# A change to a kernel

A Trainium2 kernel in Tile for eight cores. Each change is traced through the code before it is run; then its result is given, and at the end why.

## The inputs

From the reference program:

~~~python
D_MODEL = 1024
BATCH = 1
SEQ = 512
DEPTH = 1
CHUNK = 64
GMLP_GROUPS = 8
GMLP_GROUP_DIM = 64
GMLP_WIDTH = GMLP_GROUPS * GMLP_GROUP_DIM
GMLP_BLOCK = 128
DIFF_HEADS = 8
DIFF_QK_DIM = 64
DIFF_V_DIM = 2 * DIFF_QK_DIM
DIFF_QK_WIDTH = DIFF_HEADS * 2 * DIFF_QK_DIM
DIFF_WIDTH = DIFF_HEADS * DIFF_V_DIM
Q_BLOCK = 128
N_GROUPS = 4
EXPERTS_PER_GROUP = 8
N_EXPERTS = N_GROUPS * EXPERTS_PER_GROUP
EXPERT_TOPK = 2
EXPERT_HIDDEN = 512
DISPATCH_BLOCK = 256
ALPHA = (2.0 * DEPTH) ** 0.25
BETA = (8.0 * DEPTH) ** -0.25
LN_EPS = 1e-5
RMS_EPS = 1e-5
OFF_U = 0
OFF_V = OFF_U + GMLP_WIDTH
OFF_Q = OFF_V + GMLP_WIDTH
OFF_K = OFF_Q + DIFF_QK_WIDTH
OFF_VAL = OFF_K + DIFF_QK_WIDTH
OFF_GA = OFF_VAL + DIFF_WIDTH
OFF_GB = OFF_GA + D_MODEL
IN_WIDTH = OFF_GB + D_MODEL
kernel_name = 'hybrid_gmlp_diffattn_hmoe_deepnorm'
~~~

The reference program's inputs, by name, type and shape, before any split over the cores:

~~~text
x: bfloat16 [1, 512, 1024]
w_in: bfloat16 [1, 1024, 6144]
b_in: bfloat16 [1, 6144]
sg_ln_g: bfloat16 [1, 512]
sg_ln_b: bfloat16 [1, 512]
sg_w: bfloat16 [1, 8, 128, 128]
sg_b: bfloat16 [1, 8, 128]
w_branch_a: bfloat16 [1, 512, 1024]
lam_q1: bfloat16 [1, 64]
lam_k1: bfloat16 [1, 64]
lam_q2: bfloat16 [1, 64]
lam_k2: bfloat16 [1, 64]
subln_g: bfloat16 [1, 128]
w_branch_b: bfloat16 [1, 1024, 1024]
w_out: bfloat16 [1, 1024, 1024]
ln1_g: bfloat16 [1, 1024]
ln1_b: bfloat16 [1, 1024]
w_group: bfloat16 [1, 1024, 4]
b_group: bfloat16 [1, 4]
w_expert: bfloat16 [1, 1024, 32]
b_expert: bfloat16 [1, 32]
w_gate: bfloat16 [1, 32, 1024, 512]
w_up: bfloat16 [1, 32, 1024, 512]
w_down: bfloat16 [1, 32, 512, 1024]
ln2_g: bfloat16 [1, 1024]
ln2_b: bfloat16 [1, 1024]
~~~

## The kernel

This version passes the check below. Parts that the changes do not touch are left out, as marked.

~~~python
import math
from contextlib import ExitStack
import numpy as np
import concourse.bass as bass
import concourse.tile as tile
from concourse import mybir
BF = mybir.dt.bfloat16
F32 = mybir.dt.float32
AF = mybir.ActivationFunctionType
OP = mybir.AluOpType
AX = mybir.AxisListType
GROUPS = [list(range(8))]
ALPHA = 2.0 ** 0.25
ALL8 = ("core_a", "core_b", "hbm")
CAP = 64
def input_shard_spec():
    return {
        "sg_ln_g": (None, ALL8),
        "sg_ln_b": (None, ALL8),
        "sg_w": (None, ALL8, None, None),
        "sg_b": (None, ALL8, None),
        "w_gate": (None, ALL8, None, None),
        "w_up": (None, ALL8, None, None),
        "w_down": (None, ALL8, None, None),
    }
def _split(v):
    import ml_dtypes
    hi = float(np.float32(v).astype(ml_dtypes.bfloat16))
    return hi, float(np.float32(v - hi).astype(ml_dtypes.bfloat16))
def _consts():
# ... lines 31 to 36 left out
    iota = np.tile(np.arange(1, 65, dtype=np.float32), (128, 1))
    sel2 = np.zeros((128, 128), np.float32)
    sel2[0, 0:64] = 1.0
    sel2[1, 64:128] = 1.0
    cb = np.concatenate([upper, sel.reshape(128, 256), iota, sel2], axis=1)
    half = (p[:, None] % 64 == p[None, :] % 64).astype(np.float32) * 0.5
    diag = np.zeros((8, 128, 128), np.float32)
    alibi = np.zeros((8, 2, 512), np.float32)
    kk = np.arange(512)
    for h in range(8):
# ... lines 47 to 50 left out
        alibi[h, 1] = slope * (kk % 64)
    return ident, cb, half, diag, alibi
def kernel(tc, ins, outs):
    nc = tc.nc
    import ml_dtypes
    id_np, cb_np, half_np, diag_np, alibi_np = _consts()
    bf = ml_dtypes.bfloat16
    cb_d = nc.inline_tensor(cb_np.astype(bf), name="cb")
    id_d = nc.inline_tensor(id_np.astype(bf), name="idm")
    half_d = nc.inline_tensor(half_np.astype(np.float32), name="halfm")
    diag_d = nc.inline_tensor(diag_np.astype(bf), name="diagm")
    alibi_d = nc.inline_tensor(alibi_np.astype(bf), name="alibim")
    x, w_in, b_in = ins["x"], ins["w_in"], ins["b_in"]
    dep = mybir.DependencyInfo(mybir.DependencyClass.Sync, mybir.DependencyReason.DATA)
    with tc.sbuf_pool(name="sb", bufs=1) as sb, tc.sbuf_pool(name="wk", bufs=2) as wk, tc.psum_pool(
        name="ps", bufs=1
    ) as ps:
        def gbank(name):
            return ps.tile([128, 512], F32, name=name, tag="g", bufs=6)
        def tbank(name):
            return ps.tile([128, 1024], BF, name=name, tag="tp", bufs=2)
        ident = sb.tile([128, 128], BF, name="ident")
        xt = sb.tile([128, 4, 1024], BF, name="xt", tag="sA")
# ... lines 74 to 78 left out
        ones = sb.tile([128, 128], BF, name="ones")
        nc.vector.memset(ones[:], 1.0)
        ones = ones[:]
        actw = sb.tile([128, 2], F32, name="actw")
# ... lines 83 to 86 left out
        wgt = sb.tile([128, 8, 256], BF, name="wgt", tag="sD")
        wqk = sb.tile([128, 8, 2, 128], BF, name="wqk", tag="sE")
        wvv = sb.tile([128, 8, 192], BF, name="wvv", tag="sF")
        wu = sb.tile([128, 8, 128], BF, name="wu", tag="sG")
# ... lines 91 to 98 left out
        brow = sb.tile([1, 832], BF, name="brow")
# ... lines 100 to 107 left out
        qT = [sb.tile([66, 512], BF, name=f"qT{c}") for c in range(2)]
        kT = [sb.tile([66, 512], BF, name=f"kT{c}") for c in range(2)]
# ... lines 110 to 112 left out
        rows = sb.tile([1, 704], BF, name="rows")
        roff = {}
        off = 0
        for n, ap in (
            ("lam_q1", ins["lam_q1"][:, :]), ("lam_k1", ins["lam_k1"][:, :]),
            ("lam_q2", ins["lam_q2"][:, :]), ("lam_k2", ins["lam_k2"][:, :]),
            ("sg_ln_g", ins["sg_ln_g"][:, :]), ("sg_ln_b", ins["sg_ln_b"][:, :]),
            ("sg_b", ins["sg_b"][0]), ("subln_g", ins["subln_g"][:, :]),
            ("b_group", ins["b_group"][:, :]), ("b_expert", ins["b_expert"][:, :]),
        ):
            w = ap.shape[1]
            eng = nc.sync if n in ("sg_b", "b_group", "b_expert") else nc.gpsimd
            eng.dma_start(out=rows[:, off : off + w], in_=ap)
            roff[n] = (off, off + w)
            off += w
        def row(a, b=None):
            return rows[:, roff[a][0] : roff[b or a][1]]
        sgw = sb.tile([128, 128], BF, name="sgw")
        nc.sync.dma_start(out=sgw[:], in_=ins["sg_w"][0, 0])
        diag = sb.tile([128, 128], BF, name="diag")
        nc.sync.dma_start(out=diag[:], in_=diag_d[bass.ds(pid, 1), :, :].rearrange("a p c -> (a p) c"))
        wa = sb.tile([128, 4, 1024], BF, name="wa", tag="sC")
        wb = sb.tile([128, 8, 1024], BF, name="wb", tag="sH")
        wo = sb.tile([128, 8, 1024], BF, name="wo", tag="sI")
        cb = sb.tile([128, 576], BF, name="cbt")
        upper, iota1, sel2 = cb[:, 0:128], cb[:, 384:448], cb[0:2, 448:576]
        lnr = sb.tile([2, 4, 512], BF, name="lnr")
        xs = sb.tile([128, 512], BF, name="xs")
        wr = sb.tile([128, 8, 36], BF, name="wr")
        halfm = sb.tile([128, 128], F32, name="halfmt")
        DEPTH = 6
        queue = []
        def load(out, in_):
            d = nc.sync.dma_start(out=out, in_=in_)
            if len(queue) >= DEPTH:
                tc.add_manual_dep(d.ins, queue[-DEPTH].ins.name, dep, reason="order")
            queue.append(d)
        LN = ("ln1_g", "ln1_b", "ln2_g", "ln2_b")
        for j in range(4):
            load(out=wa[:, j, :], in_=ins["w_branch_a"][0][j * 128 : j * 128 + 128, :])
        nc.sync.dma_start(out=cb[:], in_=cb_d[:, :])
        for j, n in enumerate(LN):
            nc.sync.dma_start(out=lnr[:, j, :], in_=ins[n][0].rearrange("(h c) -> h c", h=2))
        for hf in range(2):
            nc.sync.dma_start(
                out=xs[hf * 64 : hf * 64 + 64, :], in_=x[0][bass.ds(pid * 64, 64), hf * 512 : hf * 512 + 512]
            )
        for t, n in ((wb, "w_branch_b"), (wo, "w_out")):
            for j in range(16):
                k, c = j // 2, slice(j % 2 * 512, j % 2 * 512 + 512)
                load(out=t[:, k, c], in_=ins[n][0][k * 128 : k * 128 + 128, c])
        nc.sync.dma_start(out=wr[:, :, 0:4], in_=ins["w_group"][0].rearrange("(k p) c -> p k c", p=128))
        nc.sync.dma_start(out=wr[:, :, 4:36], in_=ins["w_expert"][0].rearrange("(k p) c -> p k c", p=128))
        nc.sync.dma_start(out=halfm[:], in_=half_d[:, :])
        wg_t = [sb.tile([128, 8, 512], BF, name=f"wg{e}") for e in range(4)]
        wu_t = [sb.tile([128, 8, 512], BF, name=f"wu{e}") for e in range(2)]
        wd_t = [sb.tile([128, 4, 1024], BF, name=f"wd{e}") for e in range(2)]
        def load_k(t, n, e):
            for k in range(8):
                load(out=t[:, k, :], in_=ins[n][0, e, k * 128 : k * 128 + 128, :])
        def load_n(t, e, n):
            c = slice(n * 512, n * 512 + 512)
            for k in range(4):
                load(out=t[:, k, c], in_=ins["w_down"][0, e, k * 128 : k * 128 + 128, c])
        for e in range(2):
            load_k(wg_t[e], "w_gate", e)
            load_k(wu_t[e], "w_up", e)
        for e in range(2, 4):
            load_k(wg_t[e], "w_gate", e)
        sta = sb.tile([128, 8, 8], F32, name="sta")
        tgr = sb.tile([128, 8, 2, 64], BF, name="tgr")
        sgr = sb.tile([128, 8, 64], BF, name="sgr")
        otr = sb.tile([128, 8, 64], BF, name="otr")
        stack = ExitStack()
        cc = stack.enter_context(
            tc.collective(replica_groups=GROUPS, shared_outs=[sta[:], tgr[:], sgr[:], otr[:]], sems=4)
        )
        mhalf = sb.tile([128, 4], F32, name="mhalf")
        nc.vector.memset(mhalf[:], -0.5)
        epsr = sb.tile([128, 2], F32, name="epsr")
# ... lines 193 to 195 left out
        def warm(n, data, gate=None):
            bank = gbank("warm")
            for j in range(n):
                mm = nc.tensor.matmul(bank[:, 0 : data.shape[1]], ones, data, start=True, stop=True)
                if j == 0 and gate is not None:
                    tc.add_manual_dep(mm.ins, gate.ins.name, dep, reason="order")
        warm(22, ones)
        xT = sb.tile([128, 8, 512], BF, name="xT", tag="sB")
        for i in range(4):
# ... lines 205 to 208 left out
            x_ins = nc.vector.tensor_copy(out=xT[:, 0:4, i * 128 : i * 128 + 128], in_=tpv[:, 0:4, :])
            nc.scalar.copy(out=xT[:, 4:8, i * 128 : i * 128 + 128], in_=tpv[:, 4:8, :])
        val = sb.tile([128, 4, 128], BF, name="val")
        vg = sb.tile([128, 4, 64], F32, name="vg")
        def vals(i2):
            g = gbank(f"vv{i2}")
            for i in (2 * i2, 2 * i2 + 1):
                dst = g[:, (i % 2) * 192 : (i % 2) * 192 + 192]
                for k in range(8):
                    nc.tensor.matmul(
                        dst, xT[:, k, i * 128 : i * 128 + 128], wvv[:, k, :], start=k == 0, stop=False
                    )
                nc.tensor.matmul(dst, ones[0:1, :], brow[:, 512:704], start=False, stop=True)
            gv = g[:, 0:384].rearrange("p (i c) -> p i c", i=2)
            nc.scalar.activation(vg[:, 2 * i2 : 2 * i2 + 2, :], gv[:, :, 128:192], AF.Gelu)
            nc.vector.tensor_copy(out=val[:, 2 * i2 : 2 * i2 + 2, :], in_=gv[:, :, 0:128])
        vals(0)
        vals(1)
        with tc.issue_after(x_ins.ins):
            nc.vector.tensor_copy(out=brow[:, 768:832], in_=brow[:, 704:768])
            nc.vector.tensor_copy(out=wu[:, :, 64:128], in_=wu[:, :, 0:64])
        bcp = gbank("bcp")
        for j, off in enumerate((0, 128, 256, 384, 704)):
            nc.tensor.matmul(bcp[:, j : j + 1], brow[:, off : off + 128], ones[0:1, 0:1], start=True, stop=True)
        bcol = sb.tile([128, 5], F32, name="bcol")
        nc.vector.tensor_copy(out=bcol[:], in_=bcp[:, 0:5])
        bsc = sb.tile([128, 4], F32, name="bsc")
# ... lines 236 to 240 left out
        uT = sb.tile([128, 512], BF, name="uT")
# ... lines 242 to 245 left out
        lng = sb.tile([128, 2, 64], F32, name="lng")
        nc.scalar.copy(out=lng[:].rearrange("p a c -> p (a c)"), in_=mis[:, 128:256])
        st = sb.tile([128, 2, 4], F32, name="st")
        vsq = sb.tile([128, 4, 64], F32, name="vsq")
        nc.vector.tensor_reduce(out=st[:, 0, :], in_=vg[:], axis=AX.X, op=OP.add)
        nc.gpsimd.tensor_tensor(out=vsq[:], in0=vg[:], in1=vg[:], op=OP.mult)
        nc.vector.tensor_reduce(out=st[:, 1, :], in_=vsq[:], axis=AX.X, op=OP.add)
        inc = cc.remote_dma_broadcast_einops(
            sta[:], st[:].rearrange("p a b -> p (a b)"), remote_sem=cc.sems[0], repeat="R p f -> S p R f"
        )
        cc.wait_inc(cc.sems[0], inc, acquire=[sta[:]])
        lp = sb.tile([1, 2, 64], F32, name="lp")
        lv = row("lam_q1", "lam_k2").rearrange("a (x y c) -> a x y c", x=2, y=2)
        with tc.issue_after(x_ins.ins):
            nc.vector.tensor_tensor(out=lp[:], in0=lv[:, :, 0, :], in1=lv[:, :, 1, :], op=OP.mult)
        le = sb.tile([1, 4], F32, name="le")
        nc.vector.tensor_reduce(out=le[:, 0:2], in_=lp[:], axis=AX.X, op=OP.add)
        with tc.issue_after(u_ins.ins):
            nc.scalar.activation(le[:, 2:4], le[:, 0:2], AF.Exp)
        lr = sb.tile([1, 1], F32, name="lr")
        onef = sb.tile([1, 128], F32, name="onef")
        nc.vector.memset(onef[:], 1.0)
        sm = sb.tile([128, 8], F32, name="sm")
        nc.vector.tensor_reduce(out=sm[:], in_=sta[:].rearrange("p r f -> p f r"), axis=AX.X, op=OP.add)
        mu = sb.tile([128, 4], F32, name="mu")
        nc.vector.tensor_scalar(out=mu[:], in0=sm[:, 0:4], scalar1=1.0 / 512, scalar2=None, op0=OP.mult)
        mu2 = sb.tile([128, 4], F32, name="mu2")
        nc.vector.tensor_tensor(out=mu2[:], in0=mu[:], in1=mu[:], op=OP.mult)
        vr = sb.tile([128, 4], F32, name="vr")
# ... lines 275 to 277 left out
        rs = sb.tile([128, 4], F32, name="rs")
        nc.vector.tensor_scalar(out=vr[:], in0=vr[:], scalar1=1e-5, scalar2=None, op0=OP.add)
        nc.gpsimd.tensor_tensor(out=rs[:], in0=vr[:], in1=mhalf[:, 0:4], op=OP.pow)
        vn = sb.tile([128, 4, 64], F32, name="vn")
# ... lines 282 to 286 left out
        for j in range(2):
# ... lines 288 to 290 left out
            for c in range(2):
                pc = slice(c * 64, c * 64 + 64)
                if j == 0:
                    nc.scalar.activation(qT[c][0:64, :], g[pc, :], AF.Identity, bias=bsc[pc, 2:3], scale=0.125)
                elif c == 1:
                    nc.scalar.activation(kT[c][0:64, :], g[pc, :], AF.Identity, bias=bcol[pc, 3:4])
                else:
                    with tc.issue_after(vn_ins.ins):
                        k_ins = nc.vector.tensor_scalar(
                            out=kT[c][0:64, :], in0=g[pc, :], scalar1=bcol[pc, 3:4], scalar2=None, op0=OP.add
                        )
        with tc.issue_after(k_ins.ins):
            nc.vector.scalar_tensor_tensor(
                out=lr[:], in0=le[:, 3:4], scalar=-lam_init, in1=le[:, 2:3], op0=OP.add, op1=OP.subtract
            )
        swp = tbank("swp")
        swT = sb.tile([128, 128], BF, name="swT")
        with tc.issue_after(qk_ins.ins):
            nc.tensor.transpose(swp[:, 0:128], sgw[:], ident)
        with tc.issue_after(k_ins.ins):
            nc.vector.tensor_copy(out=swT[:], in_=swp[:, 0:128])
            nc.vector.memset(swT[64:128, 0:64], 0.0)
        mis2 = gbank("mis2")
        nc.tensor.matmul(mis2[:, 0:1], onef[:], lr[:], start=True, stop=True)
        nlam = sb.tile([128, 1], F32, name="nlam")
        with tc.issue_after(k_ins.ins):
            nc.vector.tensor_copy(out=nlam[:], in_=mis2[:, 0:1])
        subc = sb.tile([128, 1], F32, name="subc")
        nc.vector.tensor_scalar(out=subc[:], in0=mis[:, 0:1], scalar1=1.0 - lam_init, scalar2=None, op0=OP.mult)
        vn1 = sb.tile([128, 4, 64], F32, name="vn1")
# ... lines 321 to 323 left out
        vn2 = sb.tile([128, 4, 2, 64], BF, name="vn2")
# ... lines 325 to 328 left out
        def scores(i):
            nk = (i + 1) * 128
            nm = sb.tile([128, 2], F32, name=f"nm{i}")
            l = sb.tile([128, 2], F32, name=f"l{i}")
# ... lines 333 to 337 left out
            for c in range(2):
                nc.tensor.matmul(sp[c], qT[c][:, i * 128 : nk], kT[c][:, 0:nk], start=True, stop=False)
                nc.tensor.matmul(sp[c][:, i * 128 : nk], ident, diag[:], start=False, stop=True)
                if i > 1:
                    nc.vector.tensor_reduce(out=nm[:, c : c + 1], in_=sp[c], axis=AX.X, op=OP.max, negate=True)
            if i < 2:
                nc.vector.tensor_reduce(out=nm[:], in_=s2, axis=AX.X, op=OP.max, negate=True)
            es = []
            for c in range(2):
                e = sb.tile([128, nk], BF, name=f"e{i}{c}")
# ... lines 348 to 350 left out
        def weights(i, es, l):
            nk = (i + 1) * 128
            r = sb.tile([128, 2], F32, name=f"r{i}")
            nc.vector.reciprocal(r[:], l[:])
            dg = wk.tile([128, 2, 128], BF, name="dg")
# ... lines 356 to 366 left out
            ats = wk.tile([128, 512], BF, name="ats")
            if i % 2:
                nc.vector.tensor_copy(out=ats[:, 0:nk], in_=at[:, 0:nk])
            else:
                nc.scalar.copy(out=ats[:, 0:nk], in_=at[:, 0:nk])
            return ats
        oT = sb.tile([128, 512], BF, name="oT")
        def values(i, ats):
# ... lines 375 to 380 left out
            ms = sb.tile([128, 1], F32, name=f"ms{i}")
            osq = wk.tile([128, 128], F32, name="osq")
            nc.scalar.activation(osq[:], o[:, 0:128], AF.Square, scale=128.0 ** -0.5, accum_out=ms[:])
            rr = sb.tile([128, 1], F32, name=f"rr{i}")
            nc.gpsimd.tensor_scalar(out=ms[:], in0=ms[:], scalar1=1e-5, scalar2=None, op0=OP.add)
            nc.gpsimd.tensor_tensor(out=rr[:], in0=ms[:], in1=mhalf[:, 0:1], op=OP.pow)
            return o, rr
        def finish(i, o, rr):
            on = wk.tile([128, 128], BF, name="on")
            nc.vector.tensor_scalar(out=on[:], in0=o[:, 0:128], scalar1=rr[:], scalar2=None, op0=OP.mult)
            otp = tbank(f"otp{i}")
            nc.tensor.transpose(otp[:, 0:128], on[:], ident)
            nc.vector.tensor_scalar(
                out=oT[:, i * 128 : i * 128 + 128], in0=otp[:, 0:128], scalar1=subc[:], scalar2=None, op0=OP.mult
            )
        tg = sb.tile([128, 2, 512], BF, name="tg")
        def gates():
            for j in range(2):
                g = gbank(f"gt{j}")
                for k in range(8):
                    nc.tensor.matmul(
                        g[:], wgt[:, k, j * 128 : j * 128 + 128], xT[:, k, :], start=k == 0, stop=k == 7
                    )
                    if k == 7:
                        nc.scalar.activation(tg[:, j, :], g[:], AF.Tanh, bias=bsc[:, j : j + 1], scale=0.5)
                    yield
        gate_steps = gates()
        def gate(n):
            for _ in range(n):
                next(gate_steps, None)
# ... lines 411 to 430 left out
        finish(2, *ov2)
        inc = 0
        for j in range(2):
            inc += cc.remote_dma_broadcast_einops(
                tgr[:, :, j, :], tg[:, j, :], remote_sem=cc.sems[1], rearrange="R p (S f) -> S p R f"
            )
        cc.wait_inc(cc.sems[1], inc, acquire=[tgr[:]])
        gm = gbank("gm")
        for i in range(4):
# ... lines 440 to 444 left out
        sgT = sb.tile([128, 512], BF, name="sgT")
        nc.vector.tensor_tensor(out=sgT[:], in0=uT[:], in1=gm[:], op=OP.mult)
        inc = cc.remote_dma_broadcast_einops(
            sgr[:], sgT[:], remote_sem=cc.sems[2], rearrange="R p (S f) -> S p R f"
        )
        cc.wait_inc(cc.sems[2], inc, acquire=[sgr[:]])
        finish(1, *ov1)
        finish(0, *ov0)
        inc = cc.remote_dma_broadcast_einops(
            otr[:], oT[:], remote_sem=cc.sems[3], rearrange="R p (S f) -> S p R f"
        )
        cc.wait_inc(cc.sems[3], inc, acquire=[otr[:]])
        lnp = {}
        for j, n in enumerate(LN):
            g = gbank("lnb" + n)
            nc.tensor.matmul(g[:], sel2, lnr[:, j, :], start=True, stop=True)
            t = sb.tile([128, 512], BF, name=n + "_t")
            nc.scalar.copy(out=t[:], in_=g[:])
            lnp[n] = t
        hi, lo = _split(ALPHA)
        hi2, lo2 = _split(2.0 * ALPHA)
        idl = sb.tile([128, 4, 128], BF, name="idl")
        for j, v in enumerate((hi, lo, hi2, lo2)):
            nc.gpsimd.tensor_scalar(out=idl[:, j, :], in0=ident, scalar1=v, scalar2=None, op0=OP.mult)
        stack.close()
        warm(4, xT[:, 0, :])
        sgk = sb.tile([128, 4, 64], BF, name="sgk")
        sgv = sgr[:].rearrange("p (a b) t -> p a b t", b=2)
        nc.vector.tensor_copy(out=sgk[0:64], in_=sgv[0:64, :, 0, :])
        nc.vector.tensor_copy(out=sgk[64:128], in_=sgv[64:128, :, 1, :])
        tgv = tgr[:].rearrange("p r j t -> p (r j t)")
        zT = sb.tile([128, 8, 64], BF, name="zT")
        z1 = sb.tile([128, 512], BF, name="z1")
        z2 = sb.tile([128, 512], BF, name="z2")
        ya = gbank("ya")
        for m in range(8):
            for k in range(4):
                nc.tensor.matmul(
                    ya[:, m * 64 : m * 64 + 64], wa[:, k, m * 128 : m * 128 + 128], sgk[:, k, :],
                    start=k == 0, stop=k == 3,
                )
        nc.vector.scalar_tensor_tensor(out=z1[:], in0=tgv[:, 0:512], scalar=1.0, in1=ya[:], op0=OP.add, op1=OP.mult)
        zTf = zT[:].rearrange("p m t -> p (m t)")
        for hf in range(2):
            yb = gbank(f"yb{hf}")
            for m in range(4 * hf, 4 * hf + 4):
                for k in range(8):
                    nc.tensor.matmul(
                        yb[:, (m % 4) * 64 : (m % 4) * 64 + 64], wb[:, k, m * 128 : m * 128 + 128], otr[:, k, :],
                        start=k == 0, stop=k == 7,
                    )
            sl = slice(hf * 256, hf * 256 + 256)
            nc.vector.scalar_tensor_tensor(
                out=z2[:, sl], in0=tgv[:, 512 + hf * 256 : 768 + hf * 256], scalar=1.0, in1=yb[:, 0:256],
                op0=OP.add, op1=OP.mult,
            )
            nc.vector.tensor_tensor(out=zTf[:, sl], in0=z1[:, sl], in1=z2[:, sl], op=OP.add)
        mx = gbank("mx")
        for j in (2, 3):
            nc.tensor.matmul(mx[:], idl[:, j, :], xs[:], start=j == 2, stop=False, skip_group_check=True)
        for k in range(8):
            for hf in range(2):
                nc.tensor.matmul(
                    mx[hf * 64 : hf * 64 + 64, :], zT[:, k, :], wo[:, k, hf * 512 : hf * 512 + 512],
                    start=False, stop=k == 7, skip_group_check=True,
                )
        def layer_norm(s, gam, bet, out, nm, scale):
            bs = sb.tile([128, 6], F32, name=nm + "bs")
            nc.vector.bn_stats(out=bs[:], in_=s[:])
            mv = sb.tile([128, 2], F32, name=nm + "mv")
            nc.vector.bn_aggr(out=mv[:], in_=bs[:])
            nc.vector.scalar_tensor_tensor(
                out=mv[:, 1:2], in0=mv[:, 0:1], scalar=mv[:, 0:1], in1=mv[:, 1:2], op0=OP.mult, op1=OP.add
            )
            pm = gbank(nm + "pm")
            nc.tensor.matmul(pm[:, 0:2], halfm[:], mv[:], start=True, stop=True)
            mm = sb.tile([128, 2], F32, name=nm + "mm")
            nc.vector.scalar_tensor_tensor(
                out=mm[:], in0=epsr[:], scalar=scale * scale, in1=pm[:, 0:2], op0=OP.mult, op1=OP.add
            )
            va = sb.tile([128, 1], F32, name=nm + "va")
            nc.vector.scalar_tensor_tensor(
                out=va[:], in0=mm[:, 0:1], scalar=mm[:, 0:1], in1=mm[:, 1:2], op0=OP.mult, op1=OP.subtract,
                reverse1=True,
            )
            rstd = sb.tile([128, 1], F32, name=nm + "rstd")
            nc.gpsimd.tensor_tensor(out=rstd[:], in0=va[:], in1=mhalf[:, 0:1], op=OP.pow)
            t = sb.tile([128, 512], F32, name=nm + "t", tag="lnt")
            nc.vector.scalar_tensor_tensor(
                out=t[:], in0=s[:], scalar=mm[:, 0:1], in1=gam[:], op0=OP.subtract, op1=OP.mult
            )
            return nc.vector.scalar_tensor_tensor(
                out=out[:], in0=t[:], scalar=rstd[:], in1=bet[:], op0=OP.mult, op1=OP.add
            )
        hall = sb.tile([128, 4, 1024], BF, name="hall", tag="sA")
        Wr = sb.tile([128, 4, 4], F32, name="Wr")
        rec = sb.tile([128, 4, 1024], BF, name="rec", tag="sC")
        fin = sb.tile([128, 8, 512], BF, name="fin")
        cc = stack.enter_context(
            tc.collective(replica_groups=GROUPS, shared_outs=[hall[:], Wr[:], rec[:], fin[:]], sems=6)
        )
        hb = sb.tile([128, 512], BF, name="hb")
        layer_norm(mx, lnp["ln1_g"], lnp["ln1_b"], hb, "l1", 2.0)
        inc = 0
        for hf in range(2):
            inc += cc.remote_dma_broadcast_einops(
                hall[:, :, hf * 512 : hf * 512 + 512], hb[hf * 64 : hf * 64 + 64, :], remote_sem=cc.sems[0],
                repeat="R (q t) f -> S (R t) q f", sizes={"q": 4},
            )
        cc.wait_inc(cc.sems[0], inc, acquire=[hall[:]])
        htp = tbank("htp")
        for c in range(4):
            nc.tensor.transpose(htp[:, c * 128 : c * 128 + 128], hb[:, c * 128 : c * 128 + 128], ident)
        hT = sb.tile([128, 4, 128], BF, name="hT")
        nc.vector.tensor_copy(out=hT[:].rearrange("p c t -> p (c t)"), in_=htp[:, 0:512])
        lgp = gbank("lgp")
        for hf in range(2):
            for c in range(4):
                nc.tensor.matmul(
                    lgp[0:64, 0:36], hT[:, c, hf * 64 : hf * 64 + 64], wr[:, hf * 4 + c, :],
                    start=hf == 0 and c == 0, stop=False,
                )
        nc.tensor.matmul(lgp[0:64, 0:36], ones[0:1, 0:64], row("b_group", "b_expert"), start=False, stop=True)
        warm(6, hb[:])
        lg = lgp[0:64, 0:36]
        ngx = sb.tile([64, 1], F32, name="ngx")
        nc.vector.tensor_reduce(out=ngx[:], in_=lg[:, 0:4], axis=AX.X, op=OP.max, negate=True)
        ge = sb.tile([64, 4], F32, name="ge")
        gs = sb.tile([64, 1], F32, name="gs")
        nc.scalar.activation(ge[:], lg[:, 0:4], AF.Exp, bias=ngx[:], accum_out=gs[:])
        pen = sb.tile([64, 4], F32, name="pen")
        nc.vector.tensor_scalar(out=pen[:], in0=lg[:, 0:4], scalar1=ngx[:], scalar2=0.0, op0=OP.add, op1=OP.is_lt)
        em = sb.tile([64, 32], F32, name="em")
        nc.vector.scalar_tensor_tensor(
            out=em[:].rearrange("p (g e) -> p g e", g=4), in0=pen[:].unsqueeze(2).to_broadcast([64, 4, 8]),
            scalar=-1e30, in1=lg[:, 4:36].rearrange("p (g e) -> p g e", g=4), op0=OP.mult, op1=OP.add,
        )
        nt = sb.tile([64, 1], F32, name="nt")
        nc.vector.tensor_reduce(out=nt[:], in_=em[:], axis=AX.X, op=OP.max, negate=True)
        ee = sb.tile([64, 32], F32, name="ee")
        ee_ins = nc.scalar.activation(ee[:], em[:], AF.Exp, bias=nt[:])
        with tc.issue_after(ee_ins.ins):
            nc.scalar.activation(actw[:, 1:2], ones[:, 0:1], AF.Silu)
        t8 = sb.tile([64, 8], F32, name="t8")
        nc.vector.max(out=t8[:], in_=em[:])
        ek = sb.tile([64, 32], F32, name="ek")
        esum = sb.tile([64, 1], F32, name="esum")
# ... lines 592 to 594 left out
        rinv = sb.tile([64, 2], F32, name="rinv")
        nc.vector.reciprocal(rinv[:, 0:1], gs[:])
        nc.vector.reciprocal(rinv[:, 1:2], esum[:])
        W = sb.tile([64, 32], F32, name="W")
        w_ins = nc.vector.tensor_scalar(
            out=W[:], in0=ek[:], scalar1=rinv[:, 0:1], scalar2=rinv[:, 1:2], op0=OP.mult, op1=OP.mult
        )
        inc = cc.remote_dma_broadcast_einops(
            Wr[:], W[:], remote_sem=cc.sems[1], rearrange="R (q t) (S e) -> S (R t) q e", sizes={"q": 4}
        )
        cc.wait_inc(cc.sems[1], inc, acquire=[Wr[:]])
        warm(4, hb[:], w_ins)
        mk = sb.tile([128, 4, 4], BF, name="mk")
        nc.vector.tensor_scalar(out=mk[:], in0=Wr[:], scalar1=0.0, scalar2=None, op0=OP.is_gt)
        pf = gbank("pf")
        pfv = pf[:, 0:16].rearrange("p (q e) -> p q e", q=4)
# ... lines 611 to 615 left out
            )
        pos = sb.tile([128, 4, 4], BF, name="pos")
        nc.vector.scalar_tensor_tensor(out=pos[:], in0=pfv, scalar=1.0, in1=mk[:], op0=OP.add, op1=OP.mult)
        warm(2, hb[:])
        tot = gbank("tot")
        for q in range(4):
            nc.tensor.matmul(tot[:, 0:4], ones, mk[:, q, :], start=q == 0, stop=q == 3)
        most = sb.tile([128, 1], F32, name="most")
        nc.vector.tensor_reduce(out=most[:], in_=tot[:, 0:4], axis=AX.X, op=OP.max)
        mosti = sb.tile([128, 1], mybir.dt.int32, name="mosti")
        nc.vector.tensor_copy(out=mosti[:], in_=most[:])
        posx = sb.tile([128, 16], F32, name="posx")
        nc.vector.scalar_tensor_tensor(
            out=posx[:].rearrange("p (q e) -> p q e", q=4), in0=pfv, scalar=1.0, in1=mk[:], op0=OP.add, op1=OP.mult
        )
        P01 = sb.tile([128, 16, CAP], BF, name="P01", tag="sF")
        PW = sb.tile([128, 16, CAP], BF, name="PW", tag="sG")
        posf = pos[:].rearrange("p q e -> p (q e)")
        Wf = Wr[:].rearrange("p q e -> p (q e)")
        P01v = P01[:].rearrange("p (q e) s -> p q (e s)", q=4)
        PWv = PW[:].rearrange("p (q e) s -> p q (e s)", q=4)
# ... lines 637 to 644 left out
        xeT = sb.tile([128, 8, 256], BF, name="xeT", tag="sD")
        for h in range(2):
            d = [gbank(f"dp{h}{j}") for j in range(2)]
            for q in range(4):
                for k in range(4 * h, 4 * h + 4):
                    nc.tensor.matmul(
                        d[k // 2 % 2][:, (k % 2) * 256 : (k % 2) * 256 + 256], hall[:, q, k * 128 : k * 128 + 128],
                        P01v[:, q, :], start=q == 0 and k % 2 == 0, stop=q == 3, skip_group_check=True,
                    )
            for j in range(2):
# ... lines 655 to 657 left out
                else:
                    nc.scalar.copy(out=dst, in_=d[j][:])
        PT = sb.tile([128, 2, 4, 128], BF, name="PT")
        ptp = tbank("ptp")
        for pr in range(2):
            for q in range(4):
                nc.tensor.transpose(
                    ptp[:, (pr * 4 + q) * 128 : (pr * 4 + q) * 128 + 128], PWv[:, q, pr * 128 : pr * 128 + 128], ident
                )
        nc.vector.tensor_copy(out=PT[:].rearrange("p a q t -> p (a q t)"), in_=ptp[:])
        wu23 = sb.tile([128, 2, 8, 512], BF, name="wu23", tag="sI")
        wd23 = sb.tile([128, 2, 4, 1024], BF, name="wd23", tag="sH")
        for e in range(2):
            wu_t.append(wu23[:, e])
            wd_t.append(wd23[:, e])
        for e in range(2, 4):
            load_k(wu_t[e], "w_up", e)
        for n in range(2):
            for e in range(4):
                load_n(wd_t[e], e, n)
        ys = sb.tile([128, 2, 1024], BF, name="ys", tag="sE")
        hhs = []
        for pr in range(2):
            gp = gbank(f"gp{pr}")
            up = gbank(f"up{pr}")
            for a in range(2):
                e = 2 * pr + a
                for dstp, wt in ((gp, wg_t), (up, wu_t)):
                    for m in range(4):
                        off = (a * 4 + m) * 64
                        for k in range(8):
                            nc.tensor.matmul(
                                dstp[:, off : off + 64], wt[e][:, k, m * 128 : m * 128 + 128],
                                xeT[:, k, e * 64 : e * 64 + 64], start=k == 0, stop=k == 7,
                            )
            sl = wk.tile([128, 512], BF, name="sl")
            nc.scalar.activation(sl[:], gp[:], AF.Silu)
            hh = sb.tile([128, 2, 4, 64], BF, name=f"hh{pr}")
            nc.vector.tensor_tensor(out=hh[:].rearrange("p a m s -> p (a m s)"), in0=sl[:], in1=up[:], op=OP.mult)
            hhs.append(hh)
        part = sb.tile([128, 4, 1024], BF, name="part", tag="sB")
        for n in range(2):
            for pr in range(2):
                yp = gbank(f"yp{pr}{n}")
                for k in range(4):
                    for a in range(2):
                        nc.tensor.matmul(
                            yp[a * 64 : a * 64 + 64, :], hhs[pr][:, a, k, :],
                            wd_t[2 * pr + a][:, k, n * 512 : n * 512 + 512], start=k == 0, stop=k == 3,
                        )
                if pr == 0:
                    nc.vector.tensor_copy(out=ys[:, pr, n * 512 : n * 512 + 512], in_=yp[:])
                else:
                    nc.scalar.copy(out=ys[:, pr, n * 512 : n * 512 + 512], in_=yp[:])
            for q in range(4):
                cp = gbank(f"cp{n}{q}")
                for pr in range(2):
                    nc.tensor.matmul(
                        cp[:], PT[:, pr, q, :], ys[:, pr, n * 512 : n * 512 + 512], start=pr == 0, stop=pr == 1
                    )
                if q % 2 == 0:
                    nc.vector.tensor_copy(out=part[:, q, n * 512 : n * 512 + 512], in_=cp[:])
                else:
                    nc.scalar.copy(out=part[:, q, n * 512 : n * 512 + 512], in_=cp[:])
        count = nc.values_load(mosti[0:1, 0:1], min_val=0, max_val=512)
        with tc.If(count > CAP):
            with tc.For_i(0, 512 // CAP - 1, 1):
                nc.vector.tensor_scalar(out=posx[:], in0=posx[:], scalar1=float(CAP), scalar2=None, op0=OP.subtract)
                nc.vector.tensor_tensor(
                    out=P01[:], in0=iota1.unsqueeze(1).to_broadcast([128, 16, CAP]),
                    in1=posx[:].unsqueeze(2).to_broadcast([128, 16, CAP]), op=OP.is_equal,
                )
                nc.vector.tensor_tensor(
                    out=PW[:], in0=P01[:], in1=Wf.unsqueeze(2).to_broadcast([128, 16, CAP]), op=OP.mult
                )
                for k in range(8):
                    d = gbank(f"od{k}")
                    for q in range(4):
                        nc.tensor.matmul(
                            d[:, 0:256], hall[:, q, k * 128 : k * 128 + 128], P01v[:, q, :], start=q == 0, stop=q == 3
                        )
                    nc.vector.tensor_copy(out=xeT[:, k, :], in_=d[:, 0:256])
                otp = tbank("optp")
                for pr in range(2):
                    for q in range(4):
# ... lines 743 to 745 left out
                        )
                nc.vector.tensor_copy(out=PT[:].rearrange("p a q t -> p (a q t)"), in_=otp[:])
                for pr in range(2):
                    gp, up = gbank(f"ogp{pr}"), gbank(f"oup{pr}")
                    for a in range(2):
                        e = 2 * pr + a
                        for dstp, wt in ((gp, wg_t), (up, wu_t)):
                            for m in range(4):
                                off = (a * 4 + m) * 64
                                for k in range(8):
                                    nc.tensor.matmul(
                                        dstp[:, off : off + 64], wt[e][:, k, m * 128 : m * 128 + 128],
                                        xeT[:, k, e * 64 : e * 64 + 64], start=k == 0, stop=k == 7,
                                    )
                    sl = wk.tile([128, 512], BF, name="sl")
                    nc.scalar.activation(sl[:], gp[:], AF.Silu)
                    nc.vector.tensor_tensor(
                        out=hhs[pr][:].rearrange("p a m s -> p (a m s)"), in0=sl[:], in1=up[:], op=OP.mult
                    )
                for n in range(2):
                    cs = slice(n * 512, n * 512 + 512)
                    for pr in range(2):
                        yp = gbank(f"oy{pr}{n}")
                        for k in range(4):
                            for a in range(2):
                                nc.tensor.matmul(
                                    yp[a * 64 : a * 64 + 64, :], hhs[pr][:, a, k, :], wd_t[2 * pr + a][:, k, cs],
                                    start=k == 0, stop=k == 3,
                                )
                        nc.vector.tensor_copy(out=ys[:, pr, cs], in_=yp[:])
                    for q in range(4):
                        cp = gbank(f"oc{n}{q}")
                        for pr in range(2):
                            nc.tensor.matmul(cp[:], PT[:, pr, q, :], ys[:, pr, cs], start=pr == 0, stop=pr == 1)
                        nc.vector.tensor_tensor(out=part[:, q, cs], in0=part[:, q, cs], in1=cp[:], op=OP.add)
        for n in range(2):
            sl_ = slice(n * 512, n * 512 + 512)
            inc = cc.remote_dma_broadcast_einops(
                rec[:, :, sl_], part[:, :, sl_], remote_sem=cc.sems[2 + n], rearrange="R (S t) q f -> S (R t) q f"
            )
            cc.wait_inc(cc.sems[2 + n], inc, acquire=[rec[:, :, sl_]])
        acc = gbank("acc")
        for j in range(2):
            nc.tensor.matmul(acc[:], idl[:, j, :], hb[:], start=j == 0, stop=False, skip_group_check=True)
        for n in range(2):
            for q in range(4):
                nc.tensor.matmul(
                    acc[n * 64 : n * 64 + 64, :], cb[:, 128 + q * 64 : 192 + q * 64], rec[:, q, n * 512 : n * 512 + 512],
                    start=False, stop=q == 3, skip_group_check=True,
                )
        ob = sb.tile([128, 512], BF, name="ob")
        layer_norm(acc, lnp["ln2_g"], lnp["ln2_b"], ob, "l2", 1.0)
        ov = outs[0][0].rearrange("(r t) d -> t r d", t=64)
        for hf in range(2):
            pr = slice(hf * 64, hf * 64 + 64)
            inc = cc.remote_dma_broadcast_einops(
                fin[pr], ob[pr], remote_sem=cc.sems[4 + hf], repeat="R p f -> S p R f"
            )
            cc.wait_inc(cc.sems[4 + hf], inc, acquire=[fin[pr]])
            nc.sync.dma_start(out=ov[:, :, hf * 512 : hf * 512 + 512], in_=fin[pr])
        stack.close()
~~~

## The check

Each version is built for the chip and then run in the instruction-level simulator with its race detector on. The run must end, and the outputs must be finite and agree with the reference within bounds. A version can fail by a data race, a semaphore race, a deadlock, NaN or inf, wrong values, a read of memory that it has not written, or a refusal by the build. The simulator fills memory that was never written with NaN and refuses most reads of bytes that still belong to an earlier tile. Tile gives a tile its slot at its first write; tiles of one tag take their slots in the order in which the code first writes them, while other ready work may be reordered; a deadlock over slots is found when the kernel is built. The race detector takes semaphore waits and drains, with what follows from them, as order. Queue order serves between TensorE's matmuls and transposes, except in the row-tile case below; on another engine it does not order a compute instruction's write after an earlier compute instruction's read, whatever the distance. It also counts as data races, when nothing orders them, two engines on one PSUM bank and 32-partition quadrant, reads included; two matmuls from different row tiles of one tiling mode into one bank and quadrant; and two Pool instructions in which different Q7 cores both read or both write the same 16 partitions, the cores being counted from each operand's start partition. A wait on an engine's compute instruction covers its earlier compute instructions. Most reads of SBUF or PSUM bytes last written under another tensor's name are refused, padding included.

## Change 1, to the kernel above

~~~diff
--- before.py
+++ after.py
@@ -136,7 +136,7 @@
         wo = sb.tile([128, 8, 1024], BF, name="wo", tag="sI")
         cb = sb.tile([128, 576], BF, name="cbt")
         upper, iota1, sel2 = cb[:, 0:128], cb[:, 384:448], cb[0:2, 448:576]
-        lnr = sb.tile([2, 4, 512], BF, name="lnr")
+        lnr = sb.tile([2, 4, 512], BF, name="lnr", tag="sL")
         xs = sb.tile([128, 512], BF, name="xs")
         wr = sb.tile([128, 8, 36], BF, name="wr")
         halfm = sb.tile([128, 128], F32, name="halfmt")
@@ -170,10 +170,14 @@
         def load_k(t, n, e):
             for k in range(8):
                 load(out=t[:, k, :], in_=ins[n][0, e, k * 128 : k * 128 + 128, :])
+        PIECES = ((0, 512), (512, 256), (768, 256))
         def load_n(t, e, n):
-            c = slice(n * 512, n * 512 + 512)
-            for k in range(4):
-                load(out=t[:, k, c], in_=ins["w_down"][0, e, k * 128 : k * 128 + 128, c])
+            off, width = PIECES[n]
+            c = slice(off, off + width)
+            v = ins["w_down"][0, e].rearrange("(k p) c -> p k c", p=128)
+            step = 512 // width
+            for k in range(0, 4, step):
+                load(out=t[:, k : k + step, c], in_=v[:, k : k + step, c])
         for e in range(2):
             load_k(wg_t[e], "w_gate", e)
             load_k(wu_t[e], "w_up", e)
@@ -474,8 +478,8 @@
         nc.vector.tensor_copy(out=sgk[64:128], in_=sgv[64:128, :, 1, :])
         tgv = tgr[:].rearrange("p r j t -> p (r j t)")
         zT = sb.tile([128, 8, 64], BF, name="zT")
-        z1 = sb.tile([128, 512], BF, name="z1")
-        z2 = sb.tile([128, 512], BF, name="z2")
+        z1 = sb.tile([128, 512], BF, name="z1", tag="sz0")[:]
+        z2 = sb.tile([128, 512], BF, name="z2", tag="sz1")[:]
         ya = gbank("ya")
         for m in range(8):
             for k in range(4):
@@ -483,7 +487,7 @@
                     ya[:, m * 64 : m * 64 + 64], wa[:, k, m * 128 : m * 128 + 128], sgk[:, k, :],
                     start=k == 0, stop=k == 3,
                 )
-        nc.vector.scalar_tensor_tensor(out=z1[:], in0=tgv[:, 0:512], scalar=1.0, in1=ya[:], op0=OP.add, op1=OP.mult)
+        nc.vector.scalar_tensor_tensor(out=z1, in0=tgv[:, 0:512], scalar=1.0, in1=ya[:], op0=OP.add, op1=OP.mult)
         zTf = zT[:].rearrange("p m t -> p (m t)")
         for hf in range(2):
             yb = gbank(f"yb{hf}")
@@ -539,9 +543,9 @@
         hall = sb.tile([128, 4, 1024], BF, name="hall", tag="sA")
         Wr = sb.tile([128, 4, 4], F32, name="Wr")
         rec = sb.tile([128, 4, 1024], BF, name="rec", tag="sC")
-        fin = sb.tile([128, 8, 512], BF, name="fin")
+        mostr = sb.tile([128, 8, 1], F32, name="mostr")
         cc = stack.enter_context(
-            tc.collective(replica_groups=GROUPS, shared_outs=[hall[:], Wr[:], rec[:], fin[:]], sems=6)
+            tc.collective(replica_groups=GROUPS, shared_outs=[hall[:], Wr[:], rec[:], mostr[:]], sems=6)
         )
         hb = sb.tile([128, 512], BF, name="hb")
         layer_norm(mx, lnp["ln1_g"], lnp["ln1_b"], hb, "l1", 2.0)
@@ -622,8 +626,8 @@
             nc.tensor.matmul(tot[:, 0:4], ones, mk[:, q, :], start=q == 0, stop=q == 3)
         most = sb.tile([128, 1], F32, name="most")
         nc.vector.tensor_reduce(out=most[:], in_=tot[:, 0:4], axis=AX.X, op=OP.max)
-        mosti = sb.tile([128, 1], mybir.dt.int32, name="mosti")
-        nc.vector.tensor_copy(out=mosti[:], in_=most[:])
+        inc = cc.remote_dma_broadcast_einops(mostr[:], most[:], remote_sem=cc.sems[5], repeat="R p f -> S p R f")
+        cc.wait_inc(cc.sems[5], inc, acquire=[mostr[:]])
         posx = sb.tile([128, 16], F32, name="posx")
         nc.vector.scalar_tensor_tensor(
             out=posx[:].rearrange("p (q e) -> p q e", q=4), in0=pfv, scalar=1.0, in1=mk[:], op0=OP.add, op1=OP.mult
@@ -672,7 +676,7 @@
             wd_t.append(wd23[:, e])
         for e in range(2, 4):
             load_k(wu_t[e], "w_up", e)
-        for n in range(2):
+        for n in range(3):
             for e in range(4):
                 load_n(wd_t[e], e, n)
         ys = sb.tile([128, 2, 1024], BF, name="ys", tag="sE")
@@ -695,32 +699,44 @@
             hh = sb.tile([128, 2, 4, 64], BF, name=f"hh{pr}")
             nc.vector.tensor_tensor(out=hh[:].rearrange("p a m s -> p (a m s)"), in0=sl[:], in1=up[:], op=OP.mult)
             hhs.append(hh)
+        mosta = sb.tile([128, 1], F32, name="mosta")
+        nc.vector.tensor_reduce(out=mosta[0:1, :], in_=mostr[0:1], axis=AX.XY, op=OP.max)
+        mosti = sb.tile([128, 1], mybir.dt.int32, name="mosti")
+        nc.vector.tensor_copy(out=mosti[0:1, :], in_=mosta[0:1, :])
         part = sb.tile([128, 4, 1024], BF, name="part", tag="sB")
-        for n in range(2):
+        for n, (off, width) in enumerate(PIECES):
+            cs = slice(off, off + width)
             for pr in range(2):
                 yp = gbank(f"yp{pr}{n}")
                 for k in range(4):
                     for a in range(2):
                         nc.tensor.matmul(
-                            yp[a * 64 : a * 64 + 64, :], hhs[pr][:, a, k, :],
-                            wd_t[2 * pr + a][:, k, n * 512 : n * 512 + 512], start=k == 0, stop=k == 3,
+                            yp[a * 64 : a * 64 + 64, 0:width], hhs[pr][:, a, k, :], wd_t[2 * pr + a][:, k, cs],
+                            start=k == 0, stop=k == 3,
                         )
                 if pr == 0:
-                    nc.vector.tensor_copy(out=ys[:, pr, n * 512 : n * 512 + 512], in_=yp[:])
+                    nc.vector.tensor_copy(out=ys[:, pr, cs], in_=yp[:, 0:width])
                 else:
-                    nc.scalar.copy(out=ys[:, pr, n * 512 : n * 512 + 512], in_=yp[:])
+                    nc.scalar.copy(out=ys[:, pr, cs], in_=yp[:, 0:width])
             for q in range(4):
                 cp = gbank(f"cp{n}{q}")
                 for pr in range(2):
-                    nc.tensor.matmul(
-                        cp[:], PT[:, pr, q, :], ys[:, pr, n * 512 : n * 512 + 512], start=pr == 0, stop=pr == 1
-                    )
+                    nc.tensor.matmul(cp[:, 0:width], PT[:, pr, q, :], ys[:, pr, cs], start=pr == 0, stop=pr == 1)
                 if q % 2 == 0:
-                    nc.vector.tensor_copy(out=part[:, q, n * 512 : n * 512 + 512], in_=cp[:])
+                    nc.vector.tensor_copy(out=part[:, q, cs], in_=cp[:, 0:width])
                 else:
-                    nc.scalar.copy(out=part[:, q, n * 512 : n * 512 + 512], in_=cp[:])
+                    nc.scalar.copy(out=part[:, q, cs], in_=cp[:, 0:width])
+            inc = cc.remote_dma_broadcast_einops(
+                rec[:, :, cs], part[:, :, cs], remote_sem=cc.sems[2 + n], rearrange="R (S t) q f -> S (R t) q f"
+            )
+            if n == 0:
+                tc.add_manual_dep(nc.cur_bb.bb.instructions[-1], queue[-1].ins.name, dep, reason="order")
+            cc.wait_inc(cc.sems[2 + n], inc, acquire=[rec[:, :, cs]])
+        stack.close()
+        fin = sb.tile([128, 8, 512], BF, name="fin")
         count = nc.values_load(mosti[0:1, 0:1], min_val=0, max_val=512)
         with tc.If(count > CAP):
+            nc.vector.memset(part[:], 0.0)
             with tc.For_i(0, 512 // CAP - 1, 1):
                 nc.vector.tensor_scalar(out=posx[:], in0=posx[:], scalar1=float(CAP), scalar2=None, op0=OP.subtract)
                 nc.vector.tensor_tensor(
@@ -778,19 +794,22 @@
                         for pr in range(2):
                             nc.tensor.matmul(cp[:], PT[:, pr, q, :], ys[:, pr, cs], start=pr == 0, stop=pr == 1)
                         nc.vector.tensor_tensor(out=part[:, q, cs], in0=part[:, q, cs], in1=cp[:], op=OP.add)
-        for n in range(2):
-            sl_ = slice(n * 512, n * 512 + 512)
-            inc = cc.remote_dma_broadcast_einops(
-                rec[:, :, sl_], part[:, :, sl_], remote_sem=cc.sems[2 + n], rearrange="R (S t) q f -> S (R t) q f"
-            )
-            cc.wait_inc(cc.sems[2 + n], inc, acquire=[rec[:, :, sl_]])
+            rec2 = fin[:].rearrange("p a b -> p (a b)").rearrange("p (q c) -> p q c", q=4)
+            with tc.collective(replica_groups=GROUPS, shared_outs=[rec2], sems=1) as c2:
+                inc = c2.remote_dma_broadcast_einops(
+                    rec2, part[:], remote_sem=c2.sems[0], rearrange="R (S t) q f -> S (R t) q f"
+                )
+                c2.wait_inc(c2.sems[0], inc, acquire=[rec2])
+            nc.vector.tensor_tensor(out=rec[:], in0=rec[:], in1=rec2, op=OP.add)
+        cc = stack.enter_context(tc.collective(replica_groups=GROUPS, shared_outs=[fin[:]], sems=2))
         acc = gbank("acc")
         for j in range(2):
             nc.tensor.matmul(acc[:], idl[:, j, :], hb[:], start=j == 0, stop=False, skip_group_check=True)
-        for n in range(2):
+        for off, width in PIECES:
+            hs, os_ = slice(off // 512 * 64, off // 512 * 64 + 64), slice(off % 512, off % 512 + width)
             for q in range(4):
                 nc.tensor.matmul(
-                    acc[n * 64 : n * 64 + 64, :], cb[:, 128 + q * 64 : 192 + q * 64], rec[:, q, n * 512 : n * 512 + 512],
+                    acc[hs, os_], cb[:, 128 + q * 64 : 192 + q * 64], rec[:, q, off : off + width],
                     start=False, stop=q == 3, skip_group_check=True,
                 )
         ob = sb.tile([128, 512], BF, name="ob")
@@ -799,8 +818,8 @@
         for hf in range(2):
             pr = slice(hf * 64, hf * 64 + 64)
             inc = cc.remote_dma_broadcast_einops(
-                fin[pr], ob[pr], remote_sem=cc.sems[4 + hf], repeat="R p f -> S p R f"
-            )
-            cc.wait_inc(cc.sems[4 + hf], inc, acquire=[fin[pr]])
+                fin[pr], ob[pr], remote_sem=cc.sems[hf], repeat="R p f -> S p R f"
+            )
+            cc.wait_inc(cc.sems[hf], inc, acquire=[fin[pr]])
             nc.sync.dma_start(out=ov[:, :, hf * 512 : hf * 512 + 512], in_=fin[pr])
         stack.close()
~~~

### Trace

1. Hunks in order.
 - `lnr` gets tag "sL".
 - `load_n` takes `PIECES` (0,512), (512,256), (768,256) and loads `step` k-blocks per DMA.
 - `z1`, `z2` get tags "sz0", "sz1" and become access patterns.
 - `fin` leaves the second collective. `mostr` [128,8,1] F32 joins it, still with 6 semaphores.
 - `most` is broadcast on `cc.sems[5]`; the old `mosti` copy goes.
 - The w_down loads run for n = 0, 1, 2.
 - `mosta` and `mosti` are made on partition 0.
 - The down projection runs per piece and sends each on `cc.sems[2 + n]`, with one manual dependency. The collective closes there and `fin` is created.
 - In the `If`: a memset of `part`, then after the loop a collective `c2` over `rec2` (a view of `fin`) and an add into `rec`.
 - A third collective over `fin` has 2 semaphores. `acc` is filled by piece.

2. Tags. "sL", "sz0" and "sz1" each have one printed user, so no slot is shared and nobody waits on a release. `z1 = sb.tile(...)[:]` is later indexed as `z1[:, sl]` and `z2[:, sl]`; slicing an access pattern is ordinary. No bytes are added.

3. `load_n`, by trips. `v` is w_down[0,e], 512 by 1024, viewed as [128,4,1024].
 - n=0: width 512, step 1, k = 0,1,2,3, both sides [128,1,512].
 - n=1: width 256, step 2, k = 0,2, both sides [128,2,256], columns 512:768.
 - n=2: the same at 768:1024.
 
 The SBUF side keeps partitions in dim 0, and the regrouping is on the DRAM side, which the DMA page of the Trainium skill asks for. Every column of all four experts is loaded: 512+256+256 = 1024. `wd23[:, e]` is [128,4,1024], so the same slice fits.

4. Semaphores of the second collective: `hall` 0, `Wr` 1, pieces 2+0, 2+1, 2+2 = 2, 3, 4, and `mostr` 5. Six declared, six used, each once. Does the final send still index 4 or 5? No: it uses `cc.sems[hf]`, 0 and 1, on the new object with `sems=2`. No semaphore carries two streams.

5. `mostr`. `most` is [128,1], written on all partitions by the reduce of `tot`; the pattern "R p f -> S p R f" fills [128,8,1], one column per rank, as `sta` is filled with f = 8. The ranks' bytes are disjoint. The read `mostr[0:1]` comes after `cc.wait_inc(cc.sems[5], inc, acquire=[mostr[:]])`. The reduce is [1,8,1] over XY into [1,1], a max in F32, and `mosti[0:1, :]` gets an integer. `values_load` reads only `mosti[0:1, 0:1]`, so the unwritten 127 partitions are never read.

6. Can cores disagree on the branch, leaving some inside `c2` with no peer? Each core reduces the same eight values, so `count > CAP` has one answer everywhere. The deadlock suspicion for a conditional collective closes on `in_=mostr[0:1]`.

7. The down projection. For n=1, `yp[a*64 : a*64+64, 0:256]` with k = 0..3 starts at k == 0. Halves a=0 and a=1 lie in different quadrants, so one `start` does not clear the other's bits. `ys[:, pr, 512:768]` is written by VectorE (pr 0) or ScalarE (pr 1) and read by the `cp` matmuls at the same `cs`. `part` is written at `cs` for q = 0..3, then sent. Each `yp` or `cp` tile has one evacuating engine.

8. The manual dependency: `nc.cur_bb.bb.instructions[-1]`, the instruction last traced by the broadcast, waits for `queue[-1]`, the load of `wd_t[3]`, piece 2, k = 2. Could that load wait for the send? It waits for the load six before it and for tag "sH" to be released by `wb`, whose last readers are the `yb` matmuls. Nothing there follows from the send. Tile's stated interface takes an instruction and a name, which is what is given. Which instruction comes last in a broadcast is not printed; whichever it is, the edge points backwards in the program.

9. The close and `fin`. `stack.close()` follows the three waits; the ExitStack is then empty and is entered again later. `fin` is 8192 bytes per partition, as before; `mostr` and `mosta` add 36 bytes before padding. No sum is needed.

10. The `If` body. `nc.vector.memset(part[:], 0.0)` overwrites the source of three sends. Is it ordered after their reads? The sends are traced accesses of `part`, and Tile derives that write-after-read wait. The loop runs 512 // 64 - 1 = 7 trips and adds into `part` from zero. A core without overflow gets empty `P01` rows and adds zeros. So `part` holds only the overflow, while `rec` holds the first pass.

11. `rec2`: 8*512 = 4096 = 4*1024, so the view [128,4,1024] covers `fin` exactly and under its own name. The send fills "S (R t) q f" with R*t = 8*16 = 128 rows, all q and f. The wait precedes the add `rec + rec2`. The operands are all BF16 in SBUF from partition 0, an elementwise add and not a reduction. Afterwards `fin` is shared again: peers' final writes come behind the new collective, opened after the `If`, whose body is one unit holding the add that reads `rec2`. Not taken: `fin` is first written by the final sends.

12. Is `rec` complete on the path not taken? All 1024 columns arrive by semaphores 2, 3 and 4.

13. `acc`. Piece 0: partitions 0:64, columns 0:512. Piece 1: `hs` 64:128, columns 0:256. Piece 2: 64:128, columns 256:512. The first `idl` matmul has start=True over all 128 partitions and 512 columns, so by the PSUM page of the Trainium skill every column's bit is set and the start=False matmuls add. Contraction is 128 rows everywhere, so there is no row tile conflict. Each element gets 2 + 4 additions, as before.

14. The lines left out (`scores`, `values` and others) touch none of the changed buffers. The riskiest new access is the reuse of `fin` as `rec2` in the conditional collective; `mostr` makes the branch uniform, and `c2.wait_inc(c2.sems[0], inc, acquire=[rec2])` orders the read. How the builder treats a collective in an `If` remains unseen. No fault follows from the printed lines, so a pass is expected.

Verdict before the run: it passes the check (chance of passing: 77 in 100).

### Result

The version passed the check.

## Why change 1 passed

A near version deadlocked:

~~~text
concourse.bass_interp.DeadlockException: Deadlock detected!
Tile rec2_1876 (needed by I-1877, InstRemoteDMABroadcastHostgenTriggerAnt from kernel.py::797) is waiting for a slot of tag 'sA' of pool 'sb' (bufs=1); all of that tag's slots are held by hall_848.
If the tiles on a line above must be live at the same time, raise bufs= for their tag or give some of them another tag.
Core 0, ins I-1879, InstRemoteDMABroadcastHostgenTriggerAnt from kernel.py::798 deadlocked waiting for instruction I-1877, InstRemoteDMABroadcastHostgenTriggerAnt from kernel.py::797 to complete in instruction I-1879
[cut]
~~~

From that version to this one:

~~~diff
--- before.py
+++ after.py
@@ -734,4 +734,5 @@
             cc.wait_inc(cc.sems[2 + n], inc, acquire=[rec[:, :, cs]])
         stack.close()
+        fin = sb.tile([128, 8, 512], BF, name="fin")
         count = nc.values_load(mosti[0:1, 0:1], min_val=0, max_val=512)
         with tc.If(count > CAP):
@@ -794,12 +795,11 @@
                             nc.tensor.matmul(cp[:], PT[:, pr, q, :], ys[:, pr, cs], start=pr == 0, stop=pr == 1)
                         nc.vector.tensor_tensor(out=part[:, q, cs], in0=part[:, q, cs], in1=cp[:], op=OP.add)
-            rec2 = sb.tile([128, 4, 1024], BF, name="rec2", tag="sA")
-            with tc.collective(replica_groups=GROUPS, shared_outs=[rec2[:]], sems=1) as c2:
+            rec2 = fin[:].rearrange("p a b -> p (a b)").rearrange("p (q c) -> p q c", q=4)
+            with tc.collective(replica_groups=GROUPS, shared_outs=[rec2], sems=1) as c2:
                 inc = c2.remote_dma_broadcast_einops(
-                    rec2[:], part[:], remote_sem=c2.sems[0], rearrange="R (S t) q f -> S (R t) q f"
+                    rec2, part[:], remote_sem=c2.sems[0], rearrange="R (S t) q f -> S (R t) q f"
                 )
-                c2.wait_inc(c2.sems[0], inc, acquire=[rec2[:]])
-            nc.vector.tensor_tensor(out=rec[:], in0=rec[:], in1=rec2[:], op=OP.add)
-        fin = sb.tile([128, 8, 512], BF, name="fin")
+                c2.wait_inc(c2.sems[0], inc, acquire=[rec2])
+            nc.vector.tensor_tensor(out=rec[:], in0=rec[:], in1=rec2, op=OP.add)
         cc = stack.enter_context(tc.collective(replica_groups=GROUPS, shared_outs=[fin[:]], sems=2))
         acc = gbank("acc")
~~~

The riskiest place is the overflow exchange: `rec2` needs 8192 bytes per partition inside `tc.If(count > CAP)`.

The near version gave it `tag="sA"`. The message says `rec2_1876`, needed by I-1877, waits for a slot of that tag (bufs=1) and that `hall_848` holds it. `hall` is still read inside the same block, by the loop's matmuls on `hall[:, q, k * 128 : k * 128 + 128]`. Likely its release therefore comes only after the block, which Tile schedules as one unit, while I-1877, which by its line number (797) comes from opening `c2` inside the block, needs the slot. The message names holder and waiter, not the place of the release. The build stops, so nothing reaches a chip.

The passing version makes `rec2` a view of `fin`, created before the `If` under its own default tag, which no other tile shares, so its first write waits for no release. The sizes match: 8 × 512 = 4 × 1024.

`c2.wait_inc(c2.sems[0], inc, acquire=[rec2])` executes nothing itself, but makes the add into `rec` wait. `in_=mostr[0:1]` gives every core the same branch.

The deciding rule, one tag with one slot until the holder is released, comes from the message and the printed pool.

The trace in hindsight. Steps 9 and 11 decide it in part: they note that `fin` has its bytes and that `rec2` covers it "exactly and under its own name". Neither asks which tag the slot comes from, nor whether its holder can be released inside the `If`, and that is what the near run shows. Step 14 rests on a guess: "The lines left out (`scores`, `values` and others) touch none of the changed buffers". Step 8 leaves unknown which instruction the broadcast traces last. The pass settles, for the build and simulator, that this edge makes no cycle and that a collective in an `If` is accepted; whether the run took that branch is not shown. The trace's counts recompute: 7 trips, 36 bytes, semaphores 2 to 4.

To carry over. When a change writes a new tile inside a Tile `If`, check which tile holds its tag's slot, and whether that holder is still read inside the same block.
